# A change to a kernel

A Trainium2 kernel in raw Bass. Each change is traced through the code before it is run; then its result is given, and at the end why.

## The inputs

From the reference program:

~~~python
D_MODEL = 1024
BATCH = 1
SEQ = 512
DEPTH = 2
GRID_W = 64
CTX_LEN = 256
Q_BLOCK = 128
ROPE_BASE = 10000.0
EPS = 1e-6
NEG_INF = -1e30
MLA_HEADS = 8
MLA_Q_RANK = 256
MLA_KV_RANK = 128
MLA_NOPE = 64
MLA_ROPE = 32
MLA_V = 64
SWA_HEADS = 8
SWA_KV_HEADS = 2
SWA_DIM = 64
SWA_WINDOW = 128
NA_HEADS = 8
NA_DIM = 64
NA_KH = 8
NA_KW = 16
GQA_HEADS = 4
GQA_KV_HEADS = 2
GQA_DIM = 128
D_FF = 2816
CONV_W = 3
EVEN_MLA_IN = MLA_Q_RANK + MLA_KV_RANK + MLA_ROPE
EVEN_SWA_IN = (SWA_HEADS + 2 * SWA_KV_HEADS) * SWA_DIM
EVEN_IN = EVEN_MLA_IN + EVEN_SWA_IN
EVEN_MIX = MLA_HEADS * MLA_V + SWA_HEADS * SWA_DIM
ODD_NA_IN = 3 * NA_HEADS * NA_DIM
ODD_GQA_IN = (GQA_HEADS + 2 * GQA_KV_HEADS) * GQA_DIM
ODD_IN = ODD_NA_IN + ODD_GQA_IN
ODD_MIX = NA_HEADS * NA_DIM + GQA_HEADS * GQA_DIM
kernel_name = 'hybrid_mla_swa_natten_gqa_convffn_prefix'
~~~

The reference program's inputs, by name, type and shape:

~~~text
x: float32 [1, 512, 1024]
c: float32 [1, 1024]
ctx: float32 [1, 256, 1024]
c_ctx: float32 [1024]
ada_w: float32 [2, 1024, 6144]
ada_b: float32 [2, 6144]
pre_mix_g: float32 [2, 1024]
post_mix_g: float32 [2, 1024]
pre_ffn_g: float32 [2, 1024]
post_ffn_g: float32 [2, 1024]
ffn_up: float32 [2, 1024, 5632]
ffn_conv_w: float32 [2, 3, 2816]
ffn_conv_b: float32 [2, 2816]
ffn_down: float32 [2, 2816, 1024]
even_w_in: float32 [1, 1024, 1184]
even_w_out: float32 [1, 1024, 1024]
mla_q_norm_g: float32 [1, 256]
mla_w_uq: float32 [1, 256, 768]
mla_kv_norm_g: float32 [1, 128]
mla_w_ukv: float32 [1, 128, 1024]
swa_sink: float32 [1, 8]
odd_w_in: float32 [1, 1024, 2560]
odd_w_out: float32 [1, 1024, 1024]
na_rpb: float32 [1, 8, 15, 31]
gqa_q_g: float32 [1, 128]
gqa_k_g: float32 [1, 128]
~~~

## The kernel

This version passes the check below. Parts that the changes do not touch are left out, as marked.

~~~python
import math
from contextlib import ExitStack
import concourse.bass as bass
import numpy as np
from concourse import mybir
P = 128
D = 1024
LAT, CTX = 512, 256
ROWS = LAT + CTX
LT, NT = LAT // P, ROWS // P
KC = D // P
GRID_W = 64
EPS = 1e-6
NEG = -1e30
Q_RANK, KV_RANK, ROPE_D, NOPE = 256, 128, 32, 64
MLA_IN = Q_RANK + KV_RANK + ROPE_D
MLA_D = NOPE + ROPE_D
EVEN_IN, ODD_IN = 1184, 2560
FF = 2816
FT = FF // P
ADA_COLS = 256
ADA_UNITS = 6 * D // ADA_COLS
# ... lines 23 to 33 left out
def run_loop(eng, first, last, body, chain=None, growth=0):
    if last <= first:
        return
    if last == first + 1:
        body(first)
        return
    with eng.Fori(first, last) as i:
        if chain is not None:
            start = chain.n
            chain.term = (i - first) * growth if growth else 0
        body(i)
        if chain is not None:
            assert chain.n - start == growth, (chain.n - start, growth)
            chain.term, chain.n = 0, start + growth * (last - first)
class Attention:
    def __init__(self, name, heads, d, dv, units, mix_chunk, banded=False, bias=None, sink=False):
# ... lines 50 to 54 left out
        self.full = units == NT
# ... lines 56 to 73 left out
        self.q_rounds = [[0, 1, 2], [3, 4, 5]] if self.full else [[0, 1], [2, 3]]
# ... lines 75 to 78 left out
        self.acols = ROWS if self.full else LAT
        self.prep_at = 1 if self.full else 0
# ... lines 81 to 92 left out
def build(nc, I, C, out):
# ... lines 94 to 105 left out
    with ctx:
# ... lines 107 to 110 left out
        G_EL, Y_EL = FT * ROWS, NT * D
# ... lines 112 to 120 left out
        conv = sb("conv", [P, 2, FT, 4])
# ... lines 122 to 137 left out
        G = arena[:, 0:G_EL].rearrange("p (t r) -> p t r", t=FT)
# ... lines 139 to 178 left out
        mla_in = [plain(MLA_IN) for _ in range(NT)]
# ... lines 180 to 222 left out
        IN_CHUNKS = [[(0, MLA_IN, range(NT)), (MLA_IN, 512, range(NT)), (MLA_IN + 512, 256, range(NT))],
# ... lines 224 to 230 left out
        CONSTS += [(g_mla[:, 0:Q_RANK], I["mla_q_norm_g"].to_broadcast([P, Q_RANK])),
                   (g_mla[:, Q_RANK:], I["mla_kv_norm_g"].to_broadcast([P, KV_RANK])),
                   (g_gqa[:, 0, :], I["gqa_q_g"].to_broadcast([P, P])),
                   (g_gqa[:, 1, :], I["gqa_k_g"].to_broadcast([P, P])),
                   (sinks[:, :], I["swa_sink"].to_broadcast([P, 8]))]
# ... lines 236 to 243 left out
        PHASES = [
            ("ada", dict(t=ADA_FIRST)),
            ("norm0", norm_growth(NT, 0, 1, 2)),
# ... lines 247 to 251 left out
            ("up0", dict(t=ADA_UNITS, mm=2 * FT, w=FT, f=FT)),
            ("down0", dict(mm=FT * N0, w=FT, ev=2 * N0, g=FT)),
# ... lines 254 to 258 left out
            ("up1", dict(mm=2 * FT, w=FT, f=FT)),
            ("down1", dict(mm=2 * FT // 2 * N1, w=FT, ev=2 * N1, g=FT)),
# ... lines 261 to 272 left out
        def ada_round(layer, g):
            if layer == 0:
                return g if g < ADA_FIRST else base("in0", "t") + ADA_IN0[g - ADA_FIRST]
            return base("up0", "t") + g
# ... lines 277 to 286 left out
        NORMS = {
            "norm0": (None, (0, 1), (0, 0), None, ("pre_mix_g", 0), None, None),
# ... lines 289 to 293 left out
        NORM_TILES = {"norm0": NT, "norm1": N0, "norm2": NT, "norm3": N1, "norm4": N1}
        NORM_STREAMS = {"norm0": 2, "norm1": 2, "norm2": 2, "norm3": 1, "norm4": 1}
        def x_source(name, t):
            k = NORMS[name][5]
            if k is None:
                return I["x"][0, t * P:(t + 1) * P, :] if t < LT else I["ctx"][0, (t - LT) * P:(t - LT + 1) * P, :]
# ... lines 300 to 303 left out
        def _(sp):
            def raw_free(u):
                at_least(sp, w_lo_done, u - 1)
            def k_unit(u, w, k0, kn, c0, cn):
                raw_free(u)
                v = w.rearrange("(k p) c -> p k c", p=P)
                dst = w_raw[:, u % 2, 0:kn * cn].rearrange("p (k c) -> p k c", c=cn)
                if kn == 1:
                    for a, b in ((0, cn // 2), (cn // 2, cn)):
                        sp.dma_start(dst[:, 0, a:b], v[:, k0, c0 + a:c0 + b]).then_inc(w_in[u % 2], 16)
                else:
                    for a, b in ((0, kn // 2), (kn // 2, kn)):
                        sp.dma_start(dst[:, a:b, :], v[:, k0 + a:k0 + b, c0:c0 + cn]).then_inc(w_in[u % 2], 16)
            def up_unit(layer, t, slot):
                v = I["ffn_up"][layer].rearrange("(k p) c -> p k c", p=P)
                for half in range(2):
                    dst = w_raw[:, slot, half * 1024:(half + 1) * 1024].rearrange("p (k c) -> p k c", k=KC)
                    sp.dma_start(dst, v[:, :, ds(up_cols(t, half), P)]).then_inc(w_in[slot], 16)
            def down_unit(layer, k, half, slot):
                for j in range(2):
                    src = I["ffn_down"][layer][ds((k + j) * P, P), half * 512:(half + 1) * 512]
                    sp.dma_start(w_raw[:, slot, j * 512:(j + 1) * 512], src).then_inc(w_in[slot], 16)
            def ada_unit(layer, g, slot):
                v = I["ada_w"][layer].rearrange("(k p) c -> p k c", p=P)
                sp.dma_start(ada_raw[:, slot], v[:, :, ds(g * ADA_COLS, ADA_COLS)]).then_inc(ada_in[slot], 16)
                b = I["ada_b"][layer:layer + 1, ds(g * ADA_COLS, ADA_COLS)]
                sp.dma_start(ada_bias[:, slot], b.to_broadcast([2, ADA_COLS])).then_inc(ada_in[slot], 16)
            def mod_loads(name):
                gate, scale, shift = NORMS[name][:3]
                last = {"norm0": 8, "norm1": 24, "norm2": 32, "norm3": 48, "norm4": 48}[name]
                for s in range(2):
                    sp.wait_ge(ada_out[s], 16 * last // 2)
                for m, lc in enumerate((gate, scale, shift)):
                    if lc is None:
                        continue
                    for v in range(NORM_STREAMS[name]):
                        src = mods[lc[0], v:v + 1, lc[1] * D:(lc[1] + 1) * D]
                        sp.dma_start(mod_row[m][v], src.to_broadcast([P, D])).then_inc(mod_in, 16)
            def gain_loads(name):
                post, pre = NORMS[name][3:5]
                for n, g in enumerate((post, pre)):
                    if g is not None:
                        src = I[g[0]][g[1]:g[1] + 1, :]
                        sp.dma_start(h_tok[n], src.to_broadcast([P, D])).then_inc(gain_in, 16)
            def x_moves(name, tiles):
                T, st = NORM_TILES[name], NORMS[name][6]
                for t in tiles:
                    if t < 2 and NORMS[name][5] is not None:
                        for s in range(2):
                            sp.wait_ge(x_st[s], 16 * base(name, "xs") // 2)
                    if t >= 2 and NORMS[name][0] is None:
                        sp.wait_ge(h_scaled, base(name, "h") + t - 1)
                    elif t >= 2:
                        sp.wait_ge(x_added, base(name, "y") + t - 1)
                        q = t - 2
                        dst = out[0, q * P:(q + 1) * P, :] if st == "out" else xs[st][q * P:(q + 1) * P, :]
                        sp.dma_start(dst, x_new[q % 2]).then_inc(x_st[q % 2], 16)
                    if t < T:
                        sp.dma_start(x_in[t % 2], x_source(name, t)).then_inc(x_ld[t % 2], 16)
            def head_loads(name, a, before):
                def rows(src, c, n, tiles=NT):
                    return src[0:tiles * P, ds(c, n)].rearrange("(t p) c -> p t c", p=P)
                def load(h, s):
                    def put(dst, src):
                        sp.dma_start(dst, src).then_inc(head_in[s], 16)
# ... lines 369 to 376 left out
                    elif a.name == "swa":
                        kv = (h // 4) * 64 if isinstance(h, int) else h * 0
                        put(q, rows(proj[0], h * 64 + MLA_IN, 64))
                        put(k, rows(proj[0], kv + MLA_IN + 512, 64))
                        put(v, rows(proj[0], kv + MLA_IN + 640, 64))
# ... lines 382 to 386 left out
                            src = toeplitz[ds(h * 15 + (1 - rl), NA_ROWS),
                                           GRID_W - 1:GRID_W - 1 + GRID_W * (TZ_W - 1)]\
                                .rearrange("r (c x) -> c r x", x=TZ_W - 1)[:, :, 0:GRID_W]
                            dst = na_bias[s][rl * GRID_W:(rl + 1) * GRID_W, :].rearrange("p (r c) -> p r c", c=GRID_W)
                            put(dst, src)
                    else:
                        put(q, rows(proj[1], h * P + 1536, P, LT))
                        kv = (h // 2) * P
                        put(k, rows(proj[1], kv + 2048, P))
                        put(v, rows(proj[1], kv + 2048 + 256, P))
                for h in range(2):
                    if before is not None:
                        pn, pa = before
                        hp = pa.heads - 2 + h
                        sp.wait_ge(t_free, base(pn, "t") + pa.prep_end(hp))
                        sp.wait_ge(v_split, base(pn, "hd") + hp + 1)
                    load(h, h)
                def pair(i):
                    for s in range(2):
                        h = i * 2 + s
                        waits = [(t_free, a.prep_end(h - 2) + base(name, "t")),
                                 (v_split, h + (base(name, "hd") - 1))]
                        if a.bias == "na":
                            waits.append((mx_done, (h - 1) * a.nu + base(name, "s")))
                        wait_apart(sp, *waits)
                        load(h, s)
                if a.name in ("swa", "gqa"):
                    for i in range(1, a.pairs):
                        pair(i)
                else:
                    pair(1)
                    run_loop(sp, 2, a.pairs, pair)
            for g in range(ADA_FIRST):
                if g >= 2:
                    sp.wait_ge(t_free, ada_round(0, g - 2) + 1)
# ... lines 422 to 432 stand in the diff
            units += [(I["even_w_out"][0], 4 * n, 4, c, 512) for c in (0, 512) for n in range(2)]
            for n in range(8):
                for g in range(ADA_FIRST + 2 * n, ADA_FIRST + 2 * n + 2):
                    sp.wait_ge(t_free, ada_round(0, g - 2) + 1)
                    ada_unit(0, g, g % 2)
                k_unit(n + 2, *units[n + 2])
            for u in (10, 11):
                k_unit(u, *units[u])
            for layer in range(2):
                names = [("mla", "swa"), ("na", "gqa")][layer]
                nm, nf = ("norm1", "norm2") if layer == 0 else ("norm3", "norm4")
                if layer == 0:
                    stages_stored(sp, base("mla", "st"))
                    sp.wait_ge(kpe_out, 16 * NT)
                else:
                    stages_stored(sp, base("in1", "st") + LT + 2 * NT)
                    sp.wait_ge(tz_out, 16)
                head_loads(names[0], ATT[layer][0], None)
                if layer == 1:
                    stages_stored(sp, base("na", "st"))
                head_loads(names[1], ATT[layer][1], (names[0], ATT[layer][0]))
                sp.wait_ge(o_lo, OL0 + base(nm, "hd"))
                mod_loads(nm)
                gain_loads(nm)
                x_moves(nm, range(2))
                up, w_up, w_down = f"up{layer}", base(f"up{layer}", "w"), base(f"down{layer}", "w")
                for t in range(2):
                    raw_free(w_up + t)
                    up_unit(layer, t, t)
                x_moves(nm, range(2, ROWT[layer] + 2))
                if layer == 0:
                    sp.wait_ge(x_added, base(nm, "y") + NT)
                    for g in range(2):
                        ada_unit(1, g, g)
                def up_trip(i):
                    for k in range(2):
                        wait_apart(sp, (w_lo_done, i * 2 + (w_up + 2 + k - 1)))
                        up_unit(layer, i * 2 + (k + 2), k)
                        if layer == 0:
                            wait_apart(sp, (t_free, i * 2 + (base(up, "t") + k + 1)))
                            ada_unit(1, i * 2 + (k + 2), k)
                run_loop(sp, 0, FT // 2 - 1, up_trip)
                for half in range(2):
                    w0 = w_down + half * (FT // 2)
                    def down_trip(i):
                        for k in range(2):
                            wait_apart(sp, (w_lo_done, i * 2 + (w0 + k - 1)))
                            down_unit(layer, i * 4 + 2 * k, half, (w0 + k) % 2)
                    down_trip(0)
                    if layer == half == 0:
                        for k in range(2):
                            sp.wait_ge(t_free, ada_round(1, FT - 2 + k) + 1)
                            ada_unit(1, FT + k, k)
                    run_loop(sp, 1, FT // 4, down_trip)
                    sp.wait_ge(w_lo_done, w0 + FT // 2 - 1 - 1)
                    down_unit(layer, 4 * (FT // 4), half, (w0 + FT // 2 - 1) % 2)
                sp.wait_ge(g_lo, base(f"down{layer}", "g") + 16)
                mod_loads(nf)
                if layer == 0:
                    w_in1 = base("in1", "w")
                    units = [(I["odd_w_in"][0], 4 * n, 4, c, cn) for c, cn, _ in IN_CHUNKS[1] for n in range(2)]
                    units += [(I["odd_w_out"][0], 4 * n, 4, c, 512) for c in (0, 512) for n in range(2)]
                    for n in range(2):
                        k_unit(w_in1 + n, *units[n])
                sp.wait_ge(g_lo, base(f"down{layer}", "g") + FT)
                gain_loads(nf)
                x_moves(nf, range(2))
                if layer == 0:
                    k_unit(w_in1 + 2, *units[2])
                x_moves(nf, range(2, NORM_TILES[nf] + 2))
                if layer == 0:
                    for n in range(3, len(units)):
                        k_unit(w_in1 + n, *units[n])
        @block.tensor
        def _(pe):
            mm = nc.tensor.matmul
            def three(out_, s_hi, s_lo, m_hi, m_lo, start=True, stop=True):
                mm(out_, s_hi, m_hi, start=start, stop=False)
                mm(out_, s_hi, m_lo, start=False, stop=False)
                return mm(out_, s_lo, m_hi, start=False, stop=stop)
            def ring_free(r):
                at_least(pe, t_free, r - 1)
            def ada_mm(use, r, slot, inc=None):
                ring_free(r)
                pe.wait_ge(ada_in[slot], use * 32)
                o = bank(6 + slot, ADA_COLS)[0:2, :]
                for k in range(KC):
                    last = mm(o, silu[:, k, :], ada_raw[:, slot, k, :], start=k == 0, stop=k == KC - 1)
                last.then_inc(t_done, 1)
            def ada_across(r, slot, count):
                ring_free(r)
                pe.wait_ge(ada_summed, count)
# ... lines 525 to 580 left out
            def in_projection(layer):
# ... lines 582 to 585 left out
                for ci, (c0, cn, tiles) in enumerate(IN_CHUNKS[layer]):
                    for n in range(2):
# ... lines 588 to 598 left out
                        if layer == 0:
                            for v in range(0 if u == 1 else u, u + 1):
                                for k in range(2):
                                    g = ADA_FIRST + 2 * v + k
                                    ada_mm(g // 2 + 1, ada_round(0, g), k)
# ... lines 604 to 607 left out
                if layer == 0:
                    pe.wait_ge(t_free, t0 + 14)
                    for kn, k0, n in ((2, 0, 384), (1, 2, 512)):
# ... lines 611 to 624 left out
                        for k in range(2):
                            g = ADA_FIRST + 2 * u + k
                            ada_mm(g // 2 + 1, ada_round(0, g), k)
                        u += 1
            def attention(name, a):
# ... lines 630 to 656 left out
                def pv(h, s, j):
                    chunks = [c for rnd in a.units[j][3] for c in rnd]
                    t = a.units[j][0]
                    b = 4 if a.full else 4 + s
# ... lines 661 to 665 left out
                def step(i, s, j, last_pair, first=False):
                    h = i * 2 + s
                    last_head = last_pair and s == 1
                    unit = h * a.nu + (S0 + j)
                    j2, s2, h2 = j + 2, s, h
                    if j2 >= a.nu:
                        j2, s2, h2 = j2 - a.nu, 1 - s, h + 1
                    if not (last_head and s2 != s):
                        if j2 == 0:
                            pe.wait_ge(t_free, a.prep_end(h2) + T0)
                        pe.wait_ge(exp_done, unit + 1)
                        scores(h2, s2, j2)
                    pe.wait_ge(p_scaled, unit + 1)
                    probs_t(h, j, last_head)
                    if not first:
                        pj, p_s, ph = (j - 1, s, h) if j else (a.nu - 1, 1 - s, h - 1)
                        pv_of(ph, p_s, pj, last_head and j > 0)
                    n = 2 * (j - a.prep_at)
                    if n in (0, 2) and not last_head:
                        if n == 0:
                            wait_head(i, s)
                        prep(h + 1, 1 - s, (n, n + 1))
# ... lines 688 to 693 left out
                def pv_of(h, s, j, last_head):
                    pe.wait_ge(t_free, a.unit_round(h, j, last_head) + (T0 + a.unit_rounds[j]))
                    if j == 0:
                        pe.wait_ge(v_split, h + (H0 + 1))
                        pe.wait_ge(o_lo, h + (H0 + OL0 - (0 if a.full else 1)))
# ... lines 699 to 707 left out
                step(0, 0, 0, False, first=True)
                def body(i):
                    for s in range(2):
                        for j in range(a.nu):
                            if s or j:
                                step(i, s, j, False)
                    step(i + 1, 0, 0, False)
                run_loop(pe, 0, a.pairs - 1, body)
                i = a.pairs - 1
                for s in range(2):
                    for j in range(a.nu):
                        if s or j:
                            step(i, s, j, True)
# ... lines 721 to 734 left out
            def feed_up(layer):
                name = f"up{layer}"
                F0, U0, full = base(name, "f"), base(name, "w"), layer == 0
                pe.wait_ge(t_free, base(name, "t"))
                pe.wait_ge(acc_evac, base(name, "ev"))
                def product(half, slot):
                    b = 3 * slot
                    wh = w_hi[:, slot, half * 1024:(half + 1) * 1024].rearrange("p (k c) -> p k c", k=KC)
                    wl = w_lo[:, slot, half * 1024:(half + 1) * 1024].rearrange("p (k c) -> p k c", k=KC)
                    regions = [(bank(b + 2 * half), slice(0, LAT))]
                    if full:
                        regions.append((bank(b + 1, CTX, CTX * half), slice(LAT, ROWS)))
                    for k in range(KC):
                        for wt, m, st, sp_ in ((wh, act_hi, k == 0, False), (wh, act_lo, False, False),
                                               (wl, act_hi, False, k == KC - 1)):
                            for o, rows in regions:
                                last = mm(o, wt[:, k, :], m[:, k, rows], start=st, stop=sp_)
                    last.then_inc(mm_done, 1)
                def tile(i, k, free):
                    pe.wait_ge(w_lo_done, i * 2 + (U0 + k + 1))
                    if free:
                        pe.wait_ge(gated, i * 2 + (F0 + k - 1))
                    product(0, k)
                    product(1, k)
                    if full:
                        ada_across(i * 2 + (base(name, "t") + k), k, i * 2 + (k + 1))
                for k in range(2):
                    tile(0, k, False)
                run_loop(pe, 1, FT // 2, lambda i: [tile(i, k, True) for k in range(2)])
            def feed_down(layer):
                name = f"down{layer}"
                U0, G0, ev = base(name, "w"), base(name, "g"), base(name, "ev")
                tiles = range(ROWT[layer])
                pe.wait_ge(gated, base(name, "f"))
                H = FT // 2
                for half in range(2):
                    def unit(i, k, start=False, stop=False):
                        n = half * H + 1 + k
                        pe.wait_ge(w_lo_done, i * 2 + (U0 + n + 1))
                        pe.wait_ge(g_lo, i * 2 + (G0 + n + 1))
# ... lines 775 to 783 stand in the diff
                    unit((H - 3) // 2, 1, stop=True)
                    for b in tiles:
                        last_use[b] = ev + b + 1
                    ev += len(tiles)
            pe.wait_ge(sc_ready, 1)
            mm(bank(0, 2)[0:2, :], silu[:, 0, :], silu[:, 0, :], start=True, stop=True).then_inc(pv_done, 1)
            for g in range(ADA_FIRST):
                ada_mm(g // 2 + 1, g, g % 2)
            pe.wait_ge(const_in, CONST_IN)
            norm_turns("norm0", lambda t: first_tile(0, t))
            in_projection(0)
            attention("mla", MLA)
            attention("swa", SWA)
            out_projection(0)
            norm_turns("norm1")
            feed_up(0)
            feed_down(0)
            norm_turns("norm2", lambda t: first_tile(1, t))
            in_projection(1)
            attention("na", NA)
            attention("gqa", GQA)
            out_projection(1)
            norm_turns("norm3")
            feed_up(1)
            feed_down(1)
        @block.scalar
        def _(act):
            A = nc.scalar.activation
            own = Chain(act, act_self)
            for dst, src in CVEC:
                act.dma_start(dst, src, allow_slow_non_contiguous=True).then_inc(c_in, 16)
            act.wait_ge(c_in, 16)
            A(cexp[:, :, :], cvec[:, :, :], ACT.Exp, scale=-1.0).then_inc(act_self, 1)
            own.n += 1
            for dst, src in CONSTS:
# ... lines 819 to 860 left out
            def projection_splits(units, u0, mm0, tiles_of, between=None):
                done = mm0
                for n, size in enumerate(units):
# ... lines 864 to 866 left out
                    if size is None:
# ... lines 868 to 870 left out
                    split_hi(u0 + n + 2, (u0 + n) % 2, size)
# ... lines 872 to 879 left out
            def attention(name, a):
# ... lines 881 to 898 left out
                def exps(h, j, unit):
                    t, lo, n, _ = a.units[j]
                    p, sb0 = j % 2, (j % 2) * 2
                    wait_apart(act, (mx_done, unit + 1))
# ... lines 903 to 914 left out
                def outputs(h, i, s):
                    b = 4 if a.full else 4 + s
# ... lines 917 to 921 left out
                def step(i, s, j, last_pair):
                    h = i * 2 + s
                    last_head = last_pair and s == 1
                    unit = h * a.nu + (S0 + j)
                    at_least(act, pv_done, unit + (PV0 - 1))
                    probs_hi(h, j, last_head)
                    j2, h2 = (j + 2, h) if j + 2 < a.nu else (j + 2 - a.nu, h + 1)
                    if not (last_head and j + 2 >= a.nu):
                        exps(h2, j2, unit + 2)
                    if j == 0 and not (isinstance(h, int) and h == 0):
                        outputs(h - 1, i - 1 if s == 0 else i, 1 - s)
                    n = 2 * (j - a.prep_at)
                    if n in (0, 2) and not last_head:
                        prep(h + 1, 2 + (1 - s), 1 - s, (n, n + 1))
# ... lines 936 to 940 left out
                step(0, 0, 0, False)
                def body(i):
                    for s in range(2):
                        for j in range(a.nu):
                            if s or j:
                                step(i, s, j, False)
                    step(i + 1, 0, 0, False)
                run_loop(act, 0, a.pairs - 1, body)
                i = a.pairs - 1
                for s in range(2):
                    for j in range(a.nu):
                        if s or j:
                            step(i, s, j, True)
# ... lines 954 to 963 left out
            def late_split(name, n, T, size):
                act.wait_ge(mm_done, base(name, "mm") + (n + 1) * T)
                w_loaded(base(name, "w") + n + 2)
                split_hi(None, n % 2, size)
            def feed_up(layer):
# ... lines 969 to 972 left out
                def tile(i, k, size, free):
                    wait_apart(act, (mm_done, i * 4 + (M0 + 2 * k + (2 if layer == 0 else 1))),
                               *([(gated, i * 2 + (F0 + k - 1))] if free else []))
                    c = conv_acc[:, k, 0:cols]
                    prm = conv[:, layer, ds(i * 2 + k, 1), :]
                    A(c, ps[:, 3 * k * 512:3 * k * 512 + cols], ACT.Identity,
                      scale=prm[:, 0, 1:2], bias=prm[:, 0, 3:4]).then_inc(centre, 1)
                    act.wait_ge(taps, i * 2 + (F0 + k + 1))
                    A(c, c, ACT.Gelu_apprx_tanh).then_inc(gelu, 1)
                    act.wait_ge(mm_done, i * 4 + (M0 + 2 * k + 2))
                    act.wait_ge(w_in[k], i * 32 + (32 * (U0 // 2) + 64))
                    split_hi(None, k, size)
                for k in range(2):
                    tile(0, k, 2048, False)
                run_loop(act, 1, FT // 2 - 1, lambda i: [tile(i, k, 2048, True) for k in range(2)])
                for k in range(2):
                    tile(FT // 2 - 1, k, 1024, True)
            def feed_down(layer, after):
# ... lines 991 to 993 left out
                H = FT // 2
# ... lines 995 to 1000 left out
                def step(i, k, half, c, w=1024, g=True):
                    n = c + k
                    done = (mm_done, i * (2 * T) + (M0 + (n + 1) * T))
                    if w:
                        wait_apart(act, done, (w_in[n % 2], i * 32 + 32 * ((U0 + n + 2) // 2 + 1)))
                        split_hi(None, n % 2, w)
                    else:
                        wait_apart(act, done)
                    if g:
                        m = n + 2 - (H if n + 2 >= H and half is None else 0)
                        g_split(i * 4 + 2 * ((n + 2) % H if half is None else n + 2 - half * H), n % 2)
                run_loop(act, 0, 4, lambda i: [step(i, k, 0, 0) for k in range(2)])
                step(0, 0, 0, 8)
                step(0, 0, None, 9)
# ... lines 1015 to 1017 left out
                step(0, 0, None, 10)
                run_loop(act, 0, 4, lambda i: [step(i, k, 1, 11) for k in range(2)])
                step(0, 0, 1, 19)
                if after:
                    late_split(name, FT - 2, T, after)
            for u in range(2):
                w_loaded(u)
                split_hi(u, u, 4 * MLA_IN)
            norm("norm0")
# ... lines 1027 to 1034 left out
            norm("norm2", lambda: late_split("down0", FT - 1, NT, 2048))
# ... lines 1036 to 1045 left out
        def _(dve):
            V = nc.vector
            own = Chain(dve, dve_self)
            def minus_hi(out_, full, hi, sem_):
                V.tensor_sub(out_, full, hi.bitcast(fp32)).then_inc(sem_, 1)
# ... lines 1051 to 1053 left out
            def ada_evac(r, slot, use):
                dve.wait_ge(t_done, r + 1)
                at_least(dve, ada_out[slot], (use - 1) * 16)
                V.tensor_add(ada_row[:, slot, :], bank(6 + slot, ADA_COLS)[0:2, :], ada_bias[:, slot, :])\
                    .then_inc(t_free, 1)
# ... lines 1059 to 1070 left out
            def ada_multiply(slot, use):
                dve.wait_ge(ada_in[slot], use * 32)
                for k in range(KC):
                    for v in range(2):
                        w, x = ada_raw[:, slot, k, :], silu[:, k, v:v + 1]
                        if k:
                            last = k == KC - 1 and v == 1
                            dve.wait_ge(dve_self, own.term + (own.n - (0 if last else 1)))
                            ins = V.scalar_tensor_tensor(out=ada_sum[:, v, :], in0=w, scalar=x,
                                                         in1=ada_sum[:, v, :], op0=ALU.mult, op1=ALU.add)
                        else:
                            ins = V.tensor_scalar(ada_sum[:, v, :], w, x, None, ALU.mult)
                        if k == KC - 1 and v == 1:
                            ins.then_inc(ada_summed, 1)
                        else:
                            own.inc(ins)
# ... lines 1087 to 1201 left out
            def in_projection(layer):
# ... lines 1203 to 1209 left out
                if layer == 0:
                    todo = [
                        dict(n=MLA_IN, norms=[(0, Q_RANK), (Q_RANK, KV_RANK)],
# ... lines 1213 to 1227 left out
                def splits_and_ada():
                    split_lo(W0 + n + 2, n % 2, sizes[n])
                    if layer == 0:
                        for k in range(2):
                            g = ADA_FIRST + 2 * n + k
                            ada_evac(ada_round(0, g), k, g // 2 + 1)
# ... lines 1234 to 1253 left out
            def attention(name, a):
# ... lines 1255 to 1274 left out
                def maxima(h, s, j, unit):
                    t, lo, n, _ = a.units[j]
                    p, sb0 = j % 2, (j % 2) * 2
                    wait_apart(dve, (s_done, unit + 1),
# ... lines 1279 to 1300 left out
                def sums(j, unit):
                    n, p = a.units[j][2], j % 2
                    dve.wait_ge(exp_done, unit + 1)
# ... lines 1304 to 1313 left out
                def outputs(h, i, s):
                    b = 4 if a.full else 4 + s
# ... lines 1316 to 1321 left out
                def step(i, s, j, last_pair):
                    h = i * 2 + s
                    last_head = last_pair and s == 1
                    unit = h * a.nu + (S0 + j)
                    j2, s2, h2 = (j + 2, s, h) if j + 2 < a.nu else (j + 2 - a.nu, 1 - s, h + 1)
                    ahead = not (last_head and j + 2 >= a.nu)
                    if ahead:
                        maxima(h2, s2, j2, unit + 2)
                    if not (last_head and j + 1 >= a.nu):
                        sums((j + 1) % a.nu, unit + 1)
                    probs_lo(h, j, last_head)
                    if j == 0 and not (isinstance(h, int) and h == 0):
                        outputs(h - 1, i - 1 if s == 0 else i, 1 - s)
                    n = 2 * (j - a.prep_at)
                    if n in (0, 2) and not last_head:
                        prep(h + 1, 2 + (1 - s), 1 - s, (n, n + 1))
                prep(0, 0, 0, range(4))
                for j in range(2):
                    maxima(0, 0, j, S0 + j)
                    if j == 0:
                        sums(j, S0 + j)
                if name == "na":
                    stages_stored(dve, base(name, "st"))
                step(0, 0, 0, False)
                grow = 0
                for u in a.units:
                    biased_unit = bool(a.bias and u[2])
                    grow += 1 + (1 if a.sink else 0) + (1 if biased_unit else 0) + (1 if a.sink else 0)
                def body(i):
                    for s in range(2):
                        for j in range(a.nu):
                            if s or j:
                                step(i, s, j, False)
                    step(i + 1, 0, 0, False)
                run_loop(dve, 0, a.pairs - 1, body, own, 2 * grow)
                i = a.pairs - 1
                for s in range(2):
                    for j in range(a.nu):
                        if s or j:
                            step(i, s, j, True)
                outputs(a.heads - 1, i, 1)
            def out_projection(layer):
                for n in range(3):
                    split_lo(base(f"out{layer}", "w") + n + 2, n % 2, 2048)
                    if n == 0:
                        modulation(("norm1", "norm3")[layer])
            def feed_up(layer):
                name = f"up{layer}"
                M0, U0, F0, T0 = (base(name, k) for k in ("mm", "w", "f", "t"))
                full = layer == 0
                cols = ROWS if full else LAT
                for s in range(2):
# ... lines 1374 to 1380 stand in the diff
                    dve.wait_ge(centre, i * 2 + (F0 + k + 1))
                    for a, b in segments:
                        own.inc(V.scalar_tensor_tensor(out=c[:, a + 1:b], in0=g[:, a:b - 1], scalar=prm[:, 0, 0:1],
                                                       in1=c[:, a + 1:b], op0=ALU.mult, op1=ALU.add))
                    own.wait()
                    for a, b in segments:
                        last = V.scalar_tensor_tensor(out=c[:, a:b - 1], in0=g[:, a + 1:b], scalar=prm[:, 0, 2:3],
                                                      in1=c[:, a:b - 1], op0=ALU.mult, op1=ALU.add)
                    last.then_inc(taps, 1)
                    dve.wait_ge(gelu, i * 2 + (F0 + k + 1))
                    dve.wait_ge(mm_done, i * 4 + (M0 + 2 * k + 2))
                    dst = G[:, ds(i * 2 + k, 1), :].rearrange("p o r -> p (o r)")
                    if full:
# ... lines 1394 to 1406 stand in the diff
                U0, G0 = base(name, "w"), base(name, "g")
                H = FT // 2
                def g_split(n, chunk_, s):
                    dve.wait_ge(g_hi, n + (G0 + 1))
                    minus_hi(act_lo[:, 2 * s:2 * s + 2, 0:cols], G[:, ds(chunk_, 2), 0:cols],
                             act_hi[:, 2 * s:2 * s + 2, 0:cols], g_lo)
                for n in range(2):
                    g_split(n, 2 * n, n)
                def step(i, k, c, half, w=1024, g=True):
                    n = c + k
                    if w:
                        split_lo(i * 2 + (U0 + n + 2), n % 2, w)
# ... lines 1419 to 1428 stand in the diff
                if layer == 0:
                    ada_evac(ada_round(1, FT + 1), 1, ADA_UNITS)
                run_loop(dve, 0, 4, lambda i: [step(i, k, 11, 1) for k in range(2)])
                step(0, 0, 19, 1)
                if after:
                    split_lo(U0 + FT, 0, after)
                modulation(("norm2", "norm4")[layer])
            own.inc(V.memset(stream[:, :, :], 0.0))
            own.wait()
            for v in range(2):
                own.inc(V.memset(stream[:, v, v:v + 1], 1.0))
            own.wait()
            V.memset(mhalf[:, :], -0.5).then_inc(o_lo, 1)
            dve.wait_ge(c_in, 16)
            dve.wait_ge(act_self, 1)
            own.inc(V.tensor_scalar_add(cexp[:, :, :], cexp[:, :, :], 1.0))
            own.wait()
            own.inc(V.reciprocal(cexp[:, :, :], cexp[:, :, :]))
            own.wait()
            V.tensor_mul(silu[:, :, :], cvec[:, :, :], cexp[:, :, :]).then_inc(sc_ready, 1)
            for g in range(ADA_FIRST):
                ada_evac(g, g % 2, g // 2 + 1)
            for u in range(2):
                split_lo(u, u, 4 * MLA_IN)
            dve.wait_ge(const_in, CONST_IN)
            own.inc(V.tensor_scalar(sinks8[:, :], sinks[:, :], 1.0 / SWA.scale, None, ALU.mult))
            modulation("norm0")
            norm("norm0")
            in_projection(0)
            attention("mla", MLA)
            attention("swa", SWA)
            out_projection(0)
            norm("norm1", lambda: split_lo(base("up0", "w") + 1, 1, 2048))
            feed_up(0)
            feed_down(0, 2048)
# ... lines 1464 to 1473 left out
        def _(pool):
# ... lines 1475 to 1508 left out
            def in_projection(layer):
                name = f"in{layer}"
                done, q, nsq = [base_staged[layer]], [base(name, "st")], [base(name, "nsq")]
                def stores(tiles, n, norm_widths, dst, latent=False):
# ... lines 1513 to 1522 left out
                    def store(t):
                        done[0] += 1
                        pool.wait_ge(staged, done[0])
                        if latent:
                            pool.dma_start(proj[0][t * P:(t + 1) * P, Q_RANK + KV_RANK:MLA_IN],
                                           mla_in[t][:, Q_RANK + KV_RANK:MLA_IN]).then_inc(kpe_out, 16)
# ... lines 1529 to 1542 left out
                def ada(n):
                    if layer == 0:
                        for k in range(2):
                            g = ADA_FIRST + 2 * n + k
                            ada_store(0, ada_round(0, g), k, g)
                n = 0
                widths = [[(Q_RANK, 1), (KV_RANK, 1)], [], []] if layer == 0 else [[], [], [], [(P, 4)], [(P, 2)]]
                for (c, cn, tiles), nw in zip(IN_CHUNKS[layer], widths):
                    ada(n)
                    stores(tiles, cn, nw, (proj[layer], c), latent=layer == 0 and n == 0)
                    ada(n + 1)
                    n += 2
                if layer == 0:
                    for dst, cols in ((mla_q, 384), (mla_kv, 512)):
                        for half in range(2):
                            stores(range(NT), cols, [], (dst, half * cols))
                        ada(n)
                        n += 1
            def attention(name, a):
# ... lines 1562 to 1573 left out
                def scale(j, unit):
                    n, p = a.units[j][2], j % 2
                    wait_apart(pool, (rc_done, unit + 1))
# ... lines 1577 to 1580 left out
                def step(i, s, j, last_pair):
                    h = i * 2 + s
                    last_head = last_pair and s == 1
                    unit = h * a.nu + (S0 + j)
                    if not (last_head and j + 2 >= a.nu):
                        scale((j + 2) % a.nu, unit + 2)
                    if j == a.prep_at and not last_head:
                        fills = head_fills[name][1 - s]
                        values(h + 1, 1 - s, i * a.load_inc + (fills + (1 if s == 0 else 2) * a.load_inc),
                               h * a.nu + (S0 + PV0))
# ... lines 1591 to 1593 left out
                step(0, 0, 0, False)
                def body(i):
                    for s in range(2):
                        for j in range(a.nu):
                            if s or j:
                                step(i, s, j, False)
                    step(i + 1, 0, 0, False)
                run_loop(pool, 0, a.pairs - 1, body, own, 2)
                i = a.pairs - 1
                for s in range(2):
                    for j in range(a.nu):
                        if s or j:
                            step(i, s, j, True)
# ... lines 1607 to 1609 left out
            norm("norm0")
            own.inc(Q.memset(rpb[:, :], 0.0))
            own.wait()
            pool.dma_start(rpb[:, 48:48 + 31], I["na_rpb"][0].rearrange("h r c -> (h r) c")).then_inc(tz_in, 16)
# ... lines 1614 to 1625 left out
            run_loop(pool, 0, FT // 2, lambda i: [ada_store(1, i * 2 + (T0 + 2 + k), k, i * 2 + (2 + k))
# ... lines 1627 to 1633 left out
            for s in range(2):
                pool.wait_ge(x_st[s], 16 * total["xs"] // 2)
                pool.wait_ge(ada_out[s], 16 * ADA_UNITS)
_INS = ["x", "ctx", "ada_w", "ada_b", "pre_mix_g", "post_mix_g", "pre_ffn_g", "post_ffn_g",
        "ffn_up", "ffn_down", "even_w_in", "even_w_out", "mla_q_norm_g",
# ... lines 1639 to 1660 left out
def kernel(**inputs):
# ... lines 1662 to 1664 left out
    arrays, I, C = {}, {}, {}
    packed = shape_constants()
    packed["streams"] = np.stack([inputs["c"][0], inputs["c_ctx"]]).reshape(2, KC, P).transpose(2, 1, 0)
    packed["conv"] = np.concatenate([inputs["ffn_conv_w"], inputs["ffn_conv_b"][:, None]], axis=1)\
        .reshape(2, 4, FT, P).transpose(3, 0, 2, 1)
    for group, named in ((I, {n: inputs[n] for n in _INS}), (C, packed)):
# ... lines 1671 to 1676 left out
    build(nc, I, C, out)
    r = _run(nc, [arrays], core_ids=[0])
    return r.results[0]["out_0"]
~~~

## The check

Each version is built for the chip and then run in the instruction-level simulator with its race detector on. The run must end, and the outputs must be finite and agree with the reference within bounds. A version can fail by a data race, a semaphore race, a deadlock, NaN or inf, wrong values, a read of memory that it has not written, or a refusal by the build. The simulator fills memory that was never written with NaN and refuses most reads of bytes that still belong to an earlier tile.

## Change 1, to the kernel above

~~~diff
--- before.py
+++ after.py
@@ -422,11 +422,10 @@
                 ada_unit(0, g, g % 2)
                 if g == 2:
                     x_moves("norm0", range(2))
-                if g in (3, 5):
-                    n = g // 2 - 1
-                    k_unit(n, I["even_w_in"][0], 4 * n, 4, 0, MLA_IN)
+            gain_loads("norm0")
+            for n in range(2):
+                k_unit(n, I["even_w_in"][0], 4 * n, 4, 0, MLA_IN)
             mod_loads("norm0")
-            gain_loads("norm0")
             x_moves("norm0", range(2, NT))
             units = [(I["even_w_in"][0], 4 * n, 4, c, cn) for c, cn, _ in IN_CHUNKS[0] for n in range(2)]
             units += [(I["mla_w_uq"][0], 0, 2, 0, 8 * MLA_D), (I["mla_w_ukv"][0], 0, 1, 0, 16 * NOPE)]
@@ -775,9 +774,10 @@
                         s = n % 2
                         unit_mm(s, tiles, 2, 512, (act_hi, act_lo), 2 * s, start, stop)
                     unit(0, -1, start=True)
+                    run_loop(pe, 0, 2, lambda i: [unit(i, k) for k in range(2)])
                     if layer == half == 0:
                         ada_across(ada_round(1, FT), 0, FT + 1)
-                    run_loop(pe, 0, (H - 3) // 2, lambda i: [unit(i, k) for k in range(2)])
+                    run_loop(pe, 2, (H - 3) // 2, lambda i: [unit(i, k) for k in range(2)])
                     unit((H - 3) // 2, 0)
                     if layer == half == 0:
                         ada_across(ada_round(1, FT + 1), 1, FT + 2)
@@ -1374,7 +1374,7 @@
                     dve.wait_ge(x_st[s], 16 * base(name, "xs") // 2)
                 if full:
                     ada_multiply(0, ADA_UNITS // 2 + 1)
-                def tile(i, k, size):
+                def tile(i, k, size, ada=full):
                     prm = conv[:, layer, ds(i * 2 + k, 1), :]
                     c, g = conv_acc[:, k, :], ps[:, 3 * k * 512:3 * k * 512 + cols]
                     segments = [(0, LAT)] + ([(LAT, ROWS)] if full else [])
@@ -1394,13 +1394,13 @@
                         V.tensor_mul(dst[:, LAT:ROWS], c[:, LAT:ROWS], bank(3 * k + 1, CTX, CTX))
                     V.tensor_mul(dst[:, 0:LAT], c[:, 0:LAT], bank(3 * k + 2)).then_inc(gated, 1)
                     split_lo(i * 2 + (U0 + k + 2), k, size)
-                    if full:
+                    if ada:
                         ada_evac(i * 2 + (T0 + k), k, i + (ADA_UNITS // 2 + 1))
                         ada_multiply(1 - k, i + (ADA_UNITS // 2 + 1 + k))
                 run_loop(dve, 0, FT // 2 - 1, lambda i: [tile(i, k, 2048) for k in range(2)], own,
                          2 * (2 + 2 * KC - 1) if full else 2)
                 for k in range(2):
-                    tile(FT // 2 - 1, k, 1024)
+                    tile(FT // 2 - 1, k, 1024, full and k == 0)
             def feed_down(layer, after):
                 name = f"down{layer}"
                 cols = ROWS if layer == 0 else LAT
@@ -1419,10 +1419,12 @@
                     if g:
                         g_split(i * 2 + (n + 2), i * 4 + 2 * ((n + 2) % H if half is None else n + 2 - half * H),
                                 n % 2)
-                run_loop(dve, 0, 4, lambda i: [step(i, k, 0, 0) for k in range(2)])
-                if layer == 0:
-                    ada_evac(ada_round(1, FT), 0, ADA_UNITS)
-                    ada_multiply(1, ADA_UNITS)
+                for i in (0, 2):
+                    run_loop(dve, i, i + 2, lambda i: [step(i, k, 0, 0) for k in range(2)])
+                    if layer == 0:
+                        g = FT + i // 2
+                        ada_evac(ada_round(1, g - 1), (g - 1) % 2, (g - 1) // 2 + ADA_UNITS // 2 + 1)
+                        ada_multiply(g % 2, g // 2 + ADA_UNITS // 2 + 1)
                 step(0, 0, 8, 0)
                 step(0, 0, 9, None)
                 step(0, 0, 10, None)
~~~

### Trace

1. The diff, hunk by hunk.
   - SP prologue: the two `k_unit` loads (w_raw slots 0 and 1, `w_in`) leave the `g in (3, 5)` branch and go after the ada loop. `gain_loads("norm0")` (`h_tok`, `gain_in`) goes ahead of them and ahead of `mod_loads`.
   - PE `feed_down`: the loop of 4 trips becomes 2 + 2 in every half. `ada_across(ada_round(1, FT), 0, FT + 1)` (bank 6, `t_free`, `ada_summed`) moves between the two parts.
   - DVE `feed_up`: `tile` gets an `ada` flag, and the last tile (i = 10, k = 1) loses its `ada_evac` and `ada_multiply`.
   - DVE `feed_down`: the loop becomes 2 + 2, with an evac and a multiply after each part (`t_free`, `ada_summed`, `ada_sum`, `ada_row`, `ada_in`).

2. SP prologue. For norm0, `NORMS` has post `None` and pre `("pre_mix_g", 0)`, so `gain_loads` issues one DMA into `h_tok[1]`. It waits on nothing. `k_unit(0)` and `k_unit(1)` call `raw_free(u)`, that is `at_least(sp, w_lo_done, -1)` and `at_least(sp, w_lo_done, 0)`, which need no earlier unit.
   Does anything that these loads now follow depend on them? The ada loop waits on `t_free, ada_round(0, g - 2) + 1`. On DVE the `ada_evac` loop stands before `split_lo(u, u, 4 * MLA_IN)`, and on PE `ada_mm` stands before `norm_turns`, so the first `t_free` values do not need weights. `mod_loads` waits on `ada_out`, fed from the same rounds. No cycle arises here. The allocation of `h_tok` is in lines left out; nothing printed uses it before norm0.

3. Indices of the moved ada work, with FT = 22 and ADA_UNITS = 24. Let T0 = base("up0", "t"), so `ada_round(1, g)` = T0 + g.
   Before: the opening `ada_multiply(0, 13)` sums unit 0. Tile n evacuates round n and sums unit n + 1, so tile 21 evacuates round 21 and sums unit 22. Then `feed_down` evacuates 22, sums 23 and evacuates 23.
   After: tile 20 evacuates 20 and sums 21. In `feed_down`, i = 0 gives g = 22: `ada_evac(T0 + 21, 1, 10 + 12 + 1 = 23)` and `ada_multiply(0, 11 + 13 = 24)`. i = 2 gives g = 23: `ada_evac(T0 + 22, 0, 24)` and `ada_multiply(1, 24)`. The last `ada_evac(T0 + 23, 1, 24)` is unchanged.
   Is a use count off? The old tile 21 had i + 13 = 23 for the evac and i + 13 + 1 = 24 for the multiply. They match, and each round occurs once.

4. PE side of the same rounds. Tile 21 of `feed_up` calls `ada_across(T0 + 21, 1, 22)`: `ada_summed` 22 comes from unit 21, summed in tile 20, and the ring asks for `t_free` T0 + 20. It can run. In `feed_down`, round 22 asks for `t_free` T0 + 21 and `ada_summed` 23. The sum of unit 22 now happens on DVE after its first two trips. PE has by then issued unit(0, -1) and the units of trips 0 and 1, that is n = 0 to 4. DVE's last `g_split` before its break has index 5 and needs ACT's step for `mm_done` at M0 + 4T, which units 0 to 3 supply. So PE, ACT and DVE alone agree on the break.

5. Who else waits for evac 21? `t_free` has a further reader, SP, in the untouched code after `down_trip(0)`:
   `sp.wait_ge(t_free, ada_round(1, FT - 2 + k) + 1)` followed by `ada_unit(1, FT + k, k)`.
   k = 0: T0 + 21, reached by evac 20 in tile 20. `ada_unit(1, 22, 0)` goes out.
   k = 1: T0 + 22, reached only by evac 21, because the evacs of this stretch raise `t_free` by one each. Formerly that came in tile 21 of `feed_up`; now it comes in `feed_down`, after two loop trips.

6. What has SP loaded when it stands at k = 1? Let U0 = base("down0", "w") = w0 for half 0. `down_trip(0)` issues `down_unit(0, 0, 0, w0 % 2)` and `down_unit(0, 2, 0, (w0 + 1) % 2)`, so weight units U0 and U0 + 1. The next units, U0 + 2 onwards, come from `run_loop(sp, 1, FT // 4, down_trip)`, which stands after the wait at k = 1 on the same in-order SP stream.

7. Can DVE do its two trips with units U0 and U0 + 1 only? ACT's first step is `step(0, 0, 0, 0)`: n = 0, w = 1024, and
   `wait_apart(act, done, (w_in[n % 2], i * 32 + 32 * ((U0 + n + 2) // 2 + 1)))`.
   Each unit of a slot raises its `w_in` by 32 (two DMAs of 16). The value asked for is that of unit U0 + 2 in full. That unit has not been issued, so `w_in[0]` stays 32 short. The Trainium skill's DMA page says that the full count of 16 per DMA arrives only when the data has landed; with no DMA issued nothing arrives at all.
   ACT stops before `split_hi(None, 0, 1024)` and before its `g_split` in that step.

8. DVE's trip i = 0, k = 0: `split_lo(U0 + 2, 0, 1024)`, then `g_split(2, ...)` with `dve.wait_ge(g_hi, n + (G0 + 1))` = G0 + 3.
   Could DVE pass regardless of the body of `split_lo`, which is left out? The two starting splits use g_hi G0 + 1 and G0 + 2; G0 + 3 belongs to ACT's step 0, which sits behind the `w_in` wait. So DVE stops at the latest at `g_split(2)`, in the first trip. It never reaches `ada_evac(ada_round(1, 21), 1, 23)`.

9. PE offers no way out. unit n = 2 needs `pe.wait_ge(w_lo_done, i * 2 + (U0 + n + 1))` = U0 + 3, again unit U0 + 2. PE does not increment `t_free`; that semaphore comes from evacuations, and the PHASES line for `down0` lists no `t` rounds. The ACT and Pool code printed for this stretch holds no evacuation of such a round.
   The cycle is: SP waits for `t_free` T0 + 22; that waits for DVE's evac 21; DVE waits for `g_hi` G0 + 3; ACT waits for `w_in` of unit U0 + 2; SP issues that unit after its wait.

10. Does the old order avoid it? There, tile 21 ended with evac 21, whose `t_done` T0 + 22 came from PE's `feed_up`. DVE reached that before any step of `feed_down`, so SP passed k = 1 and loaded units 2 onwards. The new position is the sole cause, and no schedule changes it, since every link is an absolute count or program order.

11. Remaining places. The DVE chain: `run_loop` in `feed_up` still covers i = 0 to 9, with both tiles doing their ada work, so the asserted growth 2 * (2 + 2 * KC - 1) is unchanged. The shortened tile is outside that loop, and the new `ada_multiply` calls lie outside the two unchained loops. `ada_sum` is overwritten by unit 22 only after evac 21 has waited for `t_done`, so that reuse is ordered. In layer 1, `full` is false and `layer == 0` guards the new calls; splitting the loop there changes nothing in order.

12. Weighing: hunk 1 gives no printed fault, and the indices of hunks 2 to 4 are right. The delayed evac 21 closes a cycle through SP's weight loads in the first half of `down0`. It is certain on every schedule. The forecast is that the run stops in `down0` with SP, ACT, DVE and PE all waiting.

Verdict before the run: it deadlocks (chance of passing: 3 in 100).

### Result

The version deadlocked.

~~~text
DeadlockException: Deadlock detected!
simulate(): machine quiescent with 6 timeline(s) still parked — deadlock:
  Core 0: SP waits for DVE, DVE waits for ACT, ACT waits for SP.
  The program has branches, so an instruction said to be still to come may never run.
  Core 0: SP is stuck at I-466 (DMACopy, kernel.py:328): t_free (Sem117) is 299 and must be >= 300. DVE I-12452 (TensorTensor, kernel.py:1057) would add 1, but comes 12 instructions after I-12417, where DVE is stuck; 118 more instructions would add to it.
  Core 0: DVE is stuck at I-12417 (TensorTensor, kernel.py:1050): w_hi_done (Sem107) is 36 and must be >= 37. ACT I-9289 (Activation, kernel.py:822) would add 1, but comes 1 instruction after I-9288, where ACT is stuck; 37 more instructions would add to it.
  Core 0: ACT is stuck at I-9288 (EventSemaphore, just before kernel.py:822): w_in0 (Sem105) is 576 and must be >= 608. SP I-487 (DMACopy, kernel.py:325) would add 16, but comes 7 instructions after I-466, where SP is stuck; 35 more instructions would add to it.
  Core 0: PL is stuck at I-15363 (FusedRegOps, just before kernel.py:1481): t_free (Sem117) is 299 and must be >= 300. DVE I-12452 (TensorTensor, kernel.py:1057) would add 1, but comes 12 instructions after I-12417, where DVE is stuck; 118 more instructions would add to it.
  Core 0: PE is stuck at I-4638 (RegisterAlu, just before kernel.py:509): w_lo_done (Sem108) is 36 and must be >= 37. DVE I-12417 (TensorTensor, kernel.py:1050) would add 1, but DVE is stuck at it; 39 more instructions would add to it.
~~~

## Trying a fix

Step 9's cycle is the one reported: SP's `t_free` 299 of 300 is evac 21, DVE's `w_hi_done` 36 of 37 and ACT's `w_in0` 576 of 608 concern unit U0 + 2. SP must issue units through U0 + 5 before its k = 1 wait.

~~~diff
--- before.py
+++ after.py
@@ -479,9 +479,9 @@
                             down_unit(layer, i * 4 + 2 * k, half, (w0 + k) % 2)
                     down_trip(0)
-                    if layer == half == 0:
-                        for k in range(2):
+                    for k in range(2):
+                        if layer == half == 0:
                             sp.wait_ge(t_free, ada_round(1, FT - 2 + k) + 1)
                             ada_unit(1, FT + k, k)
-                    run_loop(sp, 1, FT // 4, down_trip)
+                        run_loop(sp, 1 + 2 * k, 3 + 2 * k, down_trip)
                     sp.wait_ge(w_lo_done, w0 + FT // 2 - 1 - 1)
                     down_unit(layer, 4 * (FT // 4), half, (w0 + FT // 2 - 1) % 2)
~~~

Trips 1 and 2 on SP issue units U0 + 2 to U0 + 5, exactly what DVE splits before evac 21. Their `w_lo_done` waits need at most U0 + 4, reached in DVE's second step. Unit 23 still waits for evac 21 and arrives for the multiply after DVE's fourth trip. Ranges 1 to 3 and 3 to 5 equal the old range up to `FT // 4`. The remaining risk is a left-out wait or a race that the deadlock hid, which seems small. Chance of passing: 90 in 100.

The patched version passed the check.

The run confirms the new order in the simulator; the patched version was not run on a chip. The patch cures the fault and keeps the whole change. It gives up the early issue of `ada_unit(1, 23, 1)`, which now follows weight unit U0 + 5. "Step 9's cycle is the one reported" holds for the engines, but step 9 has DVE at `g_hi`, where the message has `w_hi_done`. No other printed place needs mending.

## Why change 1 failed

The deciding rule comes from the code: each queue runs in program order, and an absolute semaphore count cannot be reached if a load needed for it stands behind the wait for it. Before the change, evac 21 stood in the last tile of `feed_up` and needed no `down0` weight unit beyond those already issued. A chip would hang too (not run); the Trainium skill's page on hangs lists unsatisfiable semaphore waits as a cause.

The trace in hindsight. The forecast was right. Steps 5 to 8 decided it: the k = 1 wait, the units loaded by then, and ACT's wait for unit U0 + 2. One link is false: step 9's cycle has DVE waiting for `g_hi` G0 + 3, where the message has it waiting for `w_hi_done`, also from ACT; the ring of engines is the same. Step 10's "tile 21 ended with evac 21" is inexact too: the `ada_multiply` of unit 22 followed the evac in that tile, as step 3 has it. The argument of step 10 does not change, because SP issues unit 22 before its k = 1 wait. The numbers agree with the message: 608 is 32 * 19, so U0 is 34; `t_free` 300 puts base("up0", "t") at 278; PE's U0 + 3 is 37.

Step 8 left the body of `split_lo` open and gave `g_split(2)` as the latest stop. The message settles it: DVE stops earlier, which fits that split. Step 12's list of waiting engines leaves out Pool, which also waits on `t_free`. Step 2's finding on the prologue rested partly on left-out lines; the patched version keeps that change and passes with it, though no run tested it alone.

To carry over. When a semaphore increment moves later on one engine, list every other queue that waits for that count, and check that none of them must first pass that wait to issue a load or make an increment which the work now ahead of the moved increment needs, directly or through another engine.
